# Sharing the second-key one-hot work between GpSimd and VectorE in the later half of the pair placement

A Trainium2 kernel in raw Bass, reviewed for correctness before it was run.

## The reference

~~~python
import jax, jax.numpy as jnp
from jax import lax
import numpy as np
import math
D_MODEL = 2048
BATCH = 1
SEQ = 256
DEPTH = 1
D_CONV = D_MODEL // 2
CONV_GROUPS = 16
CONV_WIDTH = 3
D_ATTN = D_MODEL - D_CONV
N_HEADS = 8
HEAD_DIM = D_ATTN // N_HEADS
D_MIX = D_CONV + D_ATTN
D_IN = 4 * D_CONV + 4 * D_ATTN
MOBA_BLOCK = 256
MOBA_TOPK = 3
Q_CHUNK = 64
EPS = 1e-6
def rms_norm(x, gain):
    xf = x.astype(jnp.float32)
    y = xf * lax.rsqrt(jnp.mean(xf * xf, axis=-1, keepdims=True) + EPS)
    return (y * gain.astype(jnp.float32)).astype(x.dtype)
def short_gated_conv(h, b_gate, c_gate, conv_w):
    seq = h.shape[1]
    u = c_gate * h
    u_pad = jnp.pad(u, ((0, 0), (CONV_WIDTH - 1, 0), (0, 0)))
    conv = u_pad[:, 0:seq] * conv_w[0]
    for tap in range(1, CONV_WIDTH):
        conv = conv + u_pad[:, tap:tap + seq] * conv_w[tap]
    return b_gate * conv
def moba_attention(q, k, v):
    bsz, n_heads, seq, hd = q.shape
    n_blocks = -(-seq // MOBA_BLOCK)
    pad = n_blocks * MOBA_BLOCK - seq
    k_pad = jnp.pad(k, ((0, 0), (0, 0), (0, pad), (0, 0)))
    v_pad = jnp.pad(v, ((0, 0), (0, 0), (0, pad), (0, 0)))
    k_blocks = k_pad.reshape(bsz, n_heads, n_blocks, MOBA_BLOCK, hd)
    v_blocks = v_pad.reshape(bsz, n_heads, n_blocks, MOBA_BLOCK, hd)
    k_mean = jnp.mean(k_blocks.astype(jnp.float32), axis=3)
    k_sel = min(MOBA_TOPK, n_blocks)
    scale = hd ** -0.5
    n_chunks = seq // Q_CHUNK
    q_chunks = q.reshape(bsz, n_heads, n_chunks, Q_CHUNK, hd).transpose(2, 0, 1, 3, 4)
    b_idx = jnp.arange(bsz)[:, None, None]
    h_idx = jnp.arange(n_heads)[None, :, None]
    block_ids = jnp.arange(n_blocks)
    slot_ids = jnp.arange(k_sel)
    key_offsets = jnp.arange(MOBA_BLOCK)
    def chunk_fn(args):
        ci, q_blk = args
        start = ci * Q_CHUNK
        own = start // MOBA_BLOCK
        q_pos = start + jnp.arange(Q_CHUNK)
        gate = jnp.einsum('bhqd,bhnd->bhqn', q_blk.astype(jnp.float32), k_mean)
        gate = jnp.where(block_ids < own, gate, -jnp.inf)
        _, sel = lax.top_k(gate, k_sel)
        sel_valid = slot_ids < own
        k_own = lax.dynamic_index_in_dim(k_blocks, own, axis=2, keepdims=False)
        v_own = lax.dynamic_index_in_dim(v_blocks, own, axis=2, keepdims=False)
        s_own = jnp.einsum('bhqd,bhkd->bhqk', q_blk, k_own).astype(jnp.float32) * scale
        k_pos = own * MOBA_BLOCK + key_offsets
        s_own = jnp.where(k_pos[None, :] <= q_pos[:, None], s_own, -jnp.inf)
        scores = []
        for slot in range(k_sel):
            k_g = k_blocks[b_idx, h_idx, sel[..., slot]]
            s = jnp.einsum('bhqd,bhqkd->bhqk', q_blk, k_g).astype(jnp.float32) * scale
            scores.append(jnp.where(sel_valid[slot], s, -jnp.inf))
        scores.append(s_own)
        probs = jax.nn.softmax(jnp.concatenate(scores, axis=-1), axis=-1).astype(v.dtype)
        out = jnp.einsum('bhqk,bhkd->bhqd', probs[..., k_sel * MOBA_BLOCK:], v_own)
        for slot in range(k_sel):
            v_g = v_blocks[b_idx, h_idx, sel[..., slot]]
            p_slot = probs[..., slot * MOBA_BLOCK:(slot + 1) * MOBA_BLOCK]
            out = out + jnp.einsum('bhqk,bhqkd->bhqd', p_slot, v_g)
        return out.astype(q.dtype)
    outs = lax.map(chunk_fn, (jnp.arange(n_chunks), q_chunks))
    return outs.transpose(1, 2, 0, 3, 4).reshape(bsz, n_heads, seq, hd)
def first_inputs(seed: int = 0) -> dict:
    key = jax.random.key(seed)
    ks = jax.random.split(key, 9)
    x = jax.random.normal(ks[0], (BATCH, SEQ, D_MODEL), jnp.float32)
    norm_gain = 1.0 + 0.1 * jax.random.normal(ks[1], (DEPTH, D_MODEL), jnp.float32)
    w_in = jax.random.normal(ks[2], (DEPTH, D_MODEL, D_IN), jnp.float32) * D_MODEL ** -0.5
    conv_w = jax.random.normal(ks[3], (DEPTH, CONV_WIDTH, D_CONV), jnp.float32) * CONV_WIDTH ** -0.5
    q_norm_gain = 1.0 + 0.1 * jax.random.normal(ks[4], (DEPTH, HEAD_DIM), jnp.float32)
    k_norm_gain = 1.0 + 0.1 * jax.random.normal(ks[5], (DEPTH, HEAD_DIM), jnp.float32)
    conv_out_gain = 1.0 + 0.1 * jax.random.normal(ks[6], (DEPTH, D_CONV), jnp.float32)
    attn_out_gain = 1.0 + 0.1 * jax.random.normal(ks[7], (DEPTH, D_ATTN), jnp.float32)
    w_out = jax.random.normal(ks[8], (DEPTH, D_MIX, D_MODEL), jnp.float32) * D_MIX ** -0.5
    return {"x": x, "norm_gain": norm_gain, "w_in": w_in, "conv_w": conv_w,
            "q_norm_gain": q_norm_gain, "k_norm_gain": k_norm_gain,
            "conv_out_gain": conv_out_gain, "attn_out_gain": attn_out_gain, "w_out": w_out}
def first_block(x, norm_gain, w_in, conv_w, q_norm_gain, k_norm_gain, conv_out_gain, attn_out_gain, w_out):
    bsz, seq, _ = x.shape
    split_points = [D_CONV, 2 * D_CONV, 3 * D_CONV, 4 * D_CONV,
                    4 * D_CONV + D_ATTN, 4 * D_CONV + 2 * D_ATTN, 4 * D_CONV + 3 * D_ATTN]
    for layer in range(DEPTH):
        h = rms_norm(x, norm_gain[layer])
        proj = jnp.einsum('bsd,de->bse', h, w_in[layer])
        h_conv, b_gate, c_gate, z_conv, q, k, v, z_attn = jnp.split(proj, split_points, axis=-1)
        y_conv = short_gated_conv(h_conv, b_gate, c_gate, conv_w[layer])
        y_conv = rms_norm(y_conv, conv_out_gain[layer]) * jax.nn.silu(z_conv)
        q = rms_norm(q.reshape(bsz, seq, N_HEADS, HEAD_DIM), q_norm_gain[layer]).transpose(0, 2, 1, 3)
        k = rms_norm(k.reshape(bsz, seq, N_HEADS, HEAD_DIM), k_norm_gain[layer]).transpose(0, 2, 1, 3)
        v = v.reshape(bsz, seq, N_HEADS, HEAD_DIM).transpose(0, 2, 1, 3)
        y_attn = moba_attention(q, k, v).transpose(0, 2, 1, 3).reshape(bsz, seq, D_ATTN)
        y_attn = rms_norm(y_attn, attn_out_gain[layer]) * jax.nn.silu(z_attn)
        y = jnp.concatenate([y_conv, y_attn], axis=-1)
        x = x + jnp.einsum('bse,ed->bsd', y, w_out[layer])
    return x
CONV_WIDTH_2 = D_MODEL // 2
CONV_KERNEL = 31
SSM_WIDTH = D_MODEL // 2
SSM_GROUP = 16
SSM_GROUPS = SSM_WIDTH // SSM_GROUP
SSM_STATE = 64
N_BRANCHES = 2
IN_WIDTH = 2 * CONV_WIDTH_2 + SSM_WIDTH + N_BRANCHES * D_MODEL
PEER_HEADS = 8
PEER_KEYS = 128
PEER_EXPERTS = PEER_KEYS * PEER_KEYS
PEER_QDIM = 256
PEER_HALF = PEER_QDIM // 2
PEER_TOPK = 16
PEER_TOKEN_BLOCK = 128
RMS_EPS = 1e-6
LN_EPS = 1e-5
DT_MIN = 1e-3
DT_MAX = 1e-1
def rmsnorm(x, g):
    xf = x.astype(jnp.float32)
    y = xf * lax.rsqrt(jnp.mean(xf * xf, axis=-1, keepdims=True) + RMS_EPS)
    return (y * g.astype(jnp.float32)).astype(x.dtype)
def layernorm(x, g, b):
    xf = x.astype(jnp.float32)
    mu = jnp.mean(xf, axis=-1, keepdims=True)
    var = jnp.mean(jnp.square(xf - mu), axis=-1, keepdims=True)
    y = (xf - mu) * lax.rsqrt(var + LN_EPS)
    return (y * g.astype(jnp.float32) + b.astype(jnp.float32)).astype(x.dtype)
def conformer_conv(a, w_dw, b_dw, ln_g, ln_b, w_pw):
    glu = a[..., :CONV_WIDTH_2] * jax.nn.sigmoid(a[..., CONV_WIDTH_2:])
    padded = jnp.pad(glu, ((0, 0), (CONV_KERNEL - 1, 0), (0, 0)))
    y = lax.conv_general_dilated(
        padded, w_dw.astype(glu.dtype)[:, None, :], window_strides=(1,), padding='VALID',
        dimension_numbers=('NWC', 'WIO', 'NWC'), feature_group_count=CONV_WIDTH_2)
    y = y + b_dw.astype(glu.dtype)
    y = jax.nn.silu(layernorm(y, ln_g, ln_b))
    return y @ w_pw
def s5_ssm(u, a_re, a_im, log_dt, b_re, b_im, c_re, c_im, d_skip, w_val, w_gate):
    bsz, seq, _ = u.shape
    uf = u.astype(jnp.float32)
    ug = uf.reshape(bsz, seq, SSM_GROUPS, SSM_GROUP)
    lam = lax.complex(a_re.astype(jnp.float32), a_im.astype(jnp.float32))
    dt = jnp.exp(log_dt.astype(jnp.float32))[:, None]
    lam_bar = jnp.exp(lam * dt)
    b_mat = lax.complex(b_re.astype(jnp.float32), b_im.astype(jnp.float32))
    b_bar = ((lam_bar - 1.0) / lam)[..., None] * b_mat
    bu = jnp.einsum('gph,bsgh->bsgp', b_bar, ug.astype(jnp.complex64))
    a_seq = jnp.broadcast_to(lam_bar[None, None], (1, seq, SSM_GROUPS, SSM_STATE))
    def combine(left, right):
        a_l, b_l = left
        a_r, b_r = right
        return a_r * a_l, a_r * b_l + b_r
    _, states = lax.associative_scan(combine, (a_seq, bu), axis=1)
    y = (jnp.einsum('ghp,bsgp->bsgh', c_re.astype(jnp.float32), jnp.real(states))
         - jnp.einsum('ghp,bsgp->bsgh', c_im.astype(jnp.float32), jnp.imag(states)))
    y = y.reshape(bsz, seq, SSM_WIDTH) + d_skip.astype(jnp.float32) * uf
    z = jax.nn.gelu(y).astype(u.dtype)
    return (z @ w_val) * jax.nn.sigmoid(z @ w_gate)
def peer(h, w_q, sub_keys, u_tab, v_tab):
    bsz, seq, d = h.shape
    tokens = h.reshape(bsz * seq // PEER_TOKEN_BLOCK, PEER_TOKEN_BLOCK, d)
    def block(xb):
        q = (xb @ w_q).reshape(PEER_TOKEN_BLOCK, PEER_HEADS, 2, PEER_HALF)
        s = jnp.einsum('thcd,hcnd->thcn', q, sub_keys).astype(jnp.float32)
        s_top, i_top = lax.top_k(s, PEER_TOPK)
        cand = s_top[:, :, 0, :, None] + s_top[:, :, 1, None, :]
        cand_idx = i_top[:, :, 0, :, None] * PEER_KEYS + i_top[:, :, 1, None, :]
        cand = cand.reshape(PEER_TOKEN_BLOCK, PEER_HEADS, PEER_TOPK * PEER_TOPK)
        cand_idx = cand_idx.reshape(PEER_TOKEN_BLOCK, PEER_HEADS, PEER_TOPK * PEER_TOPK)
        best, pos = lax.top_k(cand, PEER_TOPK)
        expert = jnp.take_along_axis(cand_idx, pos, axis=-1)
        gates = jax.nn.softmax(best, axis=-1).astype(xb.dtype)
        u_sel = u_tab[expert]
        v_sel = v_tab[expert]
        act = jax.nn.gelu(jnp.einsum('td,thkd->thk', xb, u_sel))
        return jnp.einsum('thk,thkd->td', gates * act, v_sel)
    out = lax.map(block, tokens)
    return out.reshape(bsz, seq, d)
def second_inputs(seed: int = 0) -> dict:
    key = jax.random.key(seed)
    ks = jax.random.split(key, 32)
    f32 = jnp.float32
    L, D = DEPTH, D_MODEL
    def nrm(k, shape, scale):
        return jax.random.normal(k, shape, f32) * scale
    n_idx = jnp.arange(SSM_STATE, dtype=f32)
    return {
        "x": nrm(ks[0], (BATCH, SEQ, D), 1.0),
        "norm_mix": 1.0 + nrm(ks[1], (L, D), 0.02),
        "w_in": nrm(ks[2], (L, D, IN_WIDTH), D ** -0.5),
        "b_gate": nrm(ks[3], (L, N_BRANCHES * D), 0.01),
        "conv_w_dw": nrm(ks[4], (L, CONV_KERNEL, CONV_WIDTH_2), CONV_KERNEL ** -0.5),
        "conv_b_dw": nrm(ks[5], (L, CONV_WIDTH_2), 0.01),
        "conv_ln_g": 1.0 + nrm(ks[6], (L, CONV_WIDTH_2), 0.02),
        "conv_ln_b": nrm(ks[7], (L, CONV_WIDTH_2), 0.01),
        "conv_w_out": nrm(ks[8], (L, CONV_WIDTH_2, D), CONV_WIDTH_2 ** -0.5),
        "ssm_a_re": -0.5 + nrm(ks[9], (L, SSM_GROUPS, SSM_STATE), 0.01),
        "ssm_a_im": math.pi * n_idx + nrm(ks[10], (L, SSM_GROUPS, SSM_STATE), 0.01),
        "ssm_log_dt": jax.random.uniform(ks[11], (L, SSM_GROUPS), f32, math.log(DT_MIN), math.log(DT_MAX)),
        "ssm_b_re": nrm(ks[12], (L, SSM_GROUPS, SSM_STATE, SSM_GROUP), (2.0 * SSM_GROUP) ** -0.5),
        "ssm_b_im": nrm(ks[13], (L, SSM_GROUPS, SSM_STATE, SSM_GROUP), (2.0 * SSM_GROUP) ** -0.5),
        "ssm_c_re": nrm(ks[14], (L, SSM_GROUPS, SSM_GROUP, SSM_STATE), (2.0 * SSM_STATE) ** -0.5),
        "ssm_c_im": nrm(ks[15], (L, SSM_GROUPS, SSM_GROUP, SSM_STATE), (2.0 * SSM_STATE) ** -0.5),
        "ssm_d": nrm(ks[16], (L, SSM_WIDTH), 1.0),
        "ssm_w_val": nrm(ks[17], (L, SSM_WIDTH, D), SSM_WIDTH ** -0.5),
        "ssm_w_gate": nrm(ks[18], (L, SSM_WIDTH, D), SSM_WIDTH ** -0.5),
        "w_out": nrm(ks[19], (L, D, D), D ** -0.5),
        "norm_ffn": 1.0 + nrm(ks[20], (L, D), 0.02),
        "peer_w_q": nrm(ks[21], (L, D, PEER_HEADS * PEER_QDIM), D ** -0.5),
        "peer_sub_keys": nrm(ks[22], (L, PEER_HEADS, 2, PEER_KEYS, PEER_HALF), PEER_HALF ** -0.5),
        "peer_u": nrm(ks[23], (L, PEER_EXPERTS, D), D ** -0.5),
        "peer_v": nrm(ks[24], (L, PEER_EXPERTS, D), PEER_HEADS ** -0.5),
        "norm_final": 1.0 + nrm(ks[25], (D,), 0.02),
    }
def second_block(x, norm_mix, w_in, b_gate, conv_w_dw, conv_b_dw, conv_ln_g, conv_ln_b, conv_w_out,
              ssm_a_re, ssm_a_im, ssm_log_dt, ssm_b_re, ssm_b_im, ssm_c_re, ssm_c_im, ssm_d,
              ssm_w_val, ssm_w_gate, w_out, norm_ffn, peer_w_q, peer_sub_keys, peer_u, peer_v,
              norm_final):
    bsz, seq, _ = x.shape
    for l in range(DEPTH):
        h = rmsnorm(x, norm_mix[l])
        proj = h @ w_in[l]
        conv_in = proj[..., :2 * CONV_WIDTH_2]
        ssm_in = proj[..., 2 * CONV_WIDTH_2:2 * CONV_WIDTH_2 + SSM_WIDTH]
        gate_in = proj[..., 2 * CONV_WIDTH_2 + SSM_WIDTH:]
        branch_conv = conformer_conv(conv_in, conv_w_dw[l], conv_b_dw[l], conv_ln_g[l], conv_ln_b[l], conv_w_out[l])
        branch_ssm = s5_ssm(ssm_in, ssm_a_re[l], ssm_a_im[l], ssm_log_dt[l], ssm_b_re[l], ssm_b_im[l],
                            ssm_c_re[l], ssm_c_im[l], ssm_d[l], ssm_w_val[l], ssm_w_gate[l])
        gates = jax.nn.sigmoid(gate_in + b_gate[l]).reshape(bsz, seq, N_BRANCHES, D_MODEL)
        merged = gates[:, :, 0, :] * branch_conv + gates[:, :, 1, :] * branch_ssm
        x = x + merged @ w_out[l]
        h = rmsnorm(x, norm_ffn[l])
        x = x + peer(h, peer_w_q[l], peer_sub_keys[l], peer_u[l], peer_v[l])
    return rmsnorm(x, norm_final)
def setup_inputs(seed=0):
    out = dict(first_inputs(seed))
    for name, value in second_inputs(seed + 1).items():
        if name != "x":
            out[name + "_2"] = value
    return out
def reference(
    x, norm_gain, w_in, conv_w, q_norm_gain, k_norm_gain, conv_out_gain, attn_out_gain, w_out,
    norm_mix_2, w_in_2, b_gate_2, conv_w_dw_2, conv_b_dw_2, conv_ln_g_2, conv_ln_b_2,
    conv_w_out_2, ssm_a_re_2, ssm_a_im_2, ssm_log_dt_2, ssm_b_re_2, ssm_b_im_2, ssm_c_re_2,
    ssm_c_im_2, ssm_d_2, ssm_w_val_2, ssm_w_gate_2, w_out_2, norm_ffn_2, peer_w_q_2,
    peer_sub_keys_2, peer_u_2, peer_v_2, norm_final_2,
):
    x = first_block(
        x, norm_gain, w_in, conv_w, q_norm_gain, k_norm_gain, conv_out_gain, attn_out_gain,
        w_out,
    )
    return second_block(
        x, norm_mix_2, w_in_2, b_gate_2, conv_w_dw_2, conv_b_dw_2, conv_ln_g_2, conv_ln_b_2,
        conv_w_out_2, ssm_a_re_2, ssm_a_im_2, ssm_log_dt_2, ssm_b_re_2, ssm_b_im_2, ssm_c_re_2,
        ssm_c_im_2, ssm_d_2, ssm_w_val_2, ssm_w_gate_2, w_out_2, norm_ffn_2, peer_w_q_2,
        peer_sub_keys_2, peer_u_2, peer_v_2, norm_final_2,
    )
_drawn_inputs = setup_inputs
def setup_inputs(seed=0):
    import zlib
    import numpy as np
    out = dict(_drawn_inputs(seed))
    spreads = {}
    factors = {'norm_mix_2': 3.772,
     'b_gate_2': 26.162,
     'conv_b_dw_2': 13.373,
     'conv_ln_g_2': 13.105,
     'conv_ln_b_2': 24.348,
     'ssm_a_re_2': 64.0,
     'ssm_a_im_2': 19.653,
     'ssm_log_dt_2': 20.602,
     'ssm_b_re_2': 31.662,
     'ssm_b_im_2': 31.44,
     'ssm_c_re_2': 32.6,
     'ssm_c_im_2': 30.749,
     'norm_final_2': 20.167,
     'norm_ffn_2': 13.841}
    for name, (base, spread) in spreads.items():
        noise = np.random.default_rng([zlib.crc32(name.encode()), seed]).standard_normal(out[name].shape)
        drawn = base * np.exp(spread * noise) if base else spread * noise
        out[name] = __import__('jax').numpy.asarray(drawn.astype(out[name].dtype))
    for name, factor in factors.items():
        out[name] = (out[name] * factor).astype(out[name].dtype)
    return out
~~~

## The kernel before

This version passed the check below.

Parts that the change does not touch are left out, as marked.

~~~python
from contextlib import ExitStack, contextmanager
import concourse.bass as bass
import concourse.mybir as mybir
F32 = mybir.dt.float32
F32R = mybir.dt.float32r
I32 = mybir.dt.int32
U32 = mybir.dt.uint32
BF16 = mybir.dt.bfloat16
ALU = mybir.AluOpType
ACT = mybir.ActivationFunctionType
AX_X = mybir.AxisListType.X
P = 128
T = 256
TT = T // P
D = 2048
KD = D // P
HALF = D // 2
KH = HALF // P
HEADS = 8
HEAD_DIM = P
EPS = 1e-6
LN_EPS = 1e-5
GROUPS, STATE, GCH = 64, 64, 16
PAIRS = GROUPS // 2
HPAIRS = PAIRS // 2
CHUNK = 16
CHUNKS = T // CHUNK
TAPS2 = 31
PEER_H, PEER_K, KEYS = 8, 16, 128
HEAD_PARTS = ((0, 1), (1, 2), (2, 3), (3, 5), (5, 8))
LATE_PARTS = ((0, 4), (4, 8))
SCORE_AFTER = [1, 4, 6, 8, 10, 12, 14, 15]
PICKS = PEER_H * PEER_K
KU = 8
UG = D - KU * P
CV = 1024
VG = D - CV
CBANKS = CV // 512
PRELOADED = (2, 3, 4)
QUERY_RING = [t for t in range(16) if t not in PRELOADED]
RING = 3
U_AT = len(QUERY_RING)
PAIR_SLABS = KEYS // 2
V_AT = U_AT + PAIR_SLABS
QUARTERS, QKEYS = 4, KEYS // 4
CLAIM = PAIR_SLABS // QUARTERS
BASE_ROWS, EARLY_ROWS, MORE_ROWS = 6, 4, 2
ROWS = BASE_ROWS + EARLY_ROWS + MORE_ROWS
EARLY_COUNT = 100
FIRST_ORDER = (6, 7, 8, 9, 0, 1, 2, 3, 4, 5)
LAST_ORDER = (4, 5, 0, 1)
LAST_ROWS = 8
LAST_AT = TT * PICKS - LAST_ROWS
FOUR_AT = LAST_AT - 2
LATE_ORDER = (10, 11, 0, 1, 2, 3, 4, 5)
def row_of(s):
    if s < EARLY_COUNT:
        return FIRST_ORDER[s % len(FIRST_ORDER)]
    if s < FOUR_AT:
        return (s - EARLY_COUNT) % BASE_ROWS
    if s < TT * PICKS:
        return LAST_ORDER[(s - FOUR_AT) % len(LAST_ORDER)]
    return LATE_ORDER[(s - TT * PICKS) % len(LATE_ORDER)]
ROW = [row_of(s) for s in range(2 * TT * PICKS)]
USES = [ROW[:s].count(ROW[s]) for s in range(len(ROW))]
U_USES = [ROW[:TT * PICKS].count(b) for b in range(ROWS)]
GROUP = 4
GROUPS_T = P // GROUP
CHUNK_T = 8
AHEAD, HELD = 6, 6
POOLED = list(range(GROUPS_T - 5))
DRAIN_SLABS = 3
SLAB = 2048
NSLAB = 4
NHIGH = 2
PSLOTS = 2
SQ = 4
TILE_IN = 0
TILE_OUT = TILE_IN + 64
TILE_IN2 = TILE_OUT + 16
TILE_GATE = TILE_IN2 + 24
TILE_CV = TILE_IN2 + 56
TILE_VG = TILE_CV + 16
TILE_OUT2 = TILE_VG + 32
TILE_WQ = TILE_OUT2 + 16
TILES = TILE_WQ + 16
PLAIN = 2
SPLIT_OUT = 64 - PLAIN
SPLIT_BRANCH = SPLIT_OUT + 15
SPLIT_GATE = SPLIT_BRANCH + 4 + 7
SPLIT_VG = SPLIT_GATE + 32
SPLIT_OUT2 = SPLIT_VG + 16
SPLIT_AT = 6
LOW_BY_DMA = (11, 13, 15, 17, 19, 21, 23)
BRANCH_SPLIT = (6, 7, 8, 9, *LOW_BY_DMA)
FIRST_BY_DMA = SPLIT_GATE - len(LOW_BY_DMA)
SPLIT_SLABS = [*range(PLAIN, 64), *range(65, 80), *(80 + t for t in BRANCH_SPLIT), *range(80 + 24, 80 + 56), *range(80 + 56 + 8, 80 + 56 + 8 + 32)]
SPLIT_TILES = [*range(TILE_IN + PLAIN, TILE_OUT), *range(TILE_OUT + 1, TILE_IN2), *(TILE_IN2 + t for t in BRANCH_SPLIT), *range(TILE_GATE, TILE_CV),
               *range(TILE_VG + 1, TILE_OUT2, 2), *range(TILE_OUT2, TILE_WQ)]
def lows_by_vector(i):
    return i + 1 if i < FIRST_BY_DMA else i + 1 - len(LOW_BY_DMA)
O_OUT, O_GATE, O_Z, O_OUT2 = KD, 2 * KD, 3 * KD, 3 * KD + KH
def split_in(t):
    return t - PLAIN
def split_tile(i):
    return SPLIT_TILES[i]
def split_tile_at(t):
    return SPLIT_TILES.index(t)
def split_slab(i):
    return SPLIT_SLABS[i]
Q0, K0, V0, ZA0, HC0, CG0, BG0, ZC0 = range(0, 64, 8)
GLU0, SIG0, SSM0, GA0, CONV0, LNSQ0 = 0, 8, 16, 24, 8, 56
def gb(n):
    return 40 + n if n < KH else n - KH
def val(u):
    return (8, 12, 48, 52)[u % 4]
BRANCH = [("glu", 0), ("sig", 0), ("glu", 1), ("sig", 1), *(("ssm", n) for n in range(4)),
          *((kind, n) for n in range(2, 8) for kind in ("glu", "sig")), *(("ssm", n) for n in range(4, 8))]
BRANCH_SLAB = {"glu": 0, "sig": KH, "ssm": 2 * KH}
BRANCH_SLOT = {"glu": GLU0, "sig": SIG0, "ssm": SSM0}
SUBT0 = 16
KEYS0 = 48
C_NORM, C_MIX, C_FFN, C_COUT, C_AOUT, C_CONV, C_QG, C_KG = 0, 16, 32, 48, 56, 64, 88, 89
C_GATE, C_CB, C_LNG, C_LNB, C_SKIP = 128, 160, 168, 176, 184
C_FINAL = 192
C_TAP = 256
LN_MEAN, LN_SQUARE, LN_VAR, LN_OUT = 19, 22, 23, 27
SSM_OUT, SSM_IN, SSM_OUT_CV = 1, 5, 13
LOW_LAGS = ((0, 6, 13, 19, 25), (3, 7, 12, 16, 20, 25, 29), (4, 9, 13, 17, 22, 26, 30))
LOW_STEPS = (1, 2, 3, 4, 6, 7, 8, 9, 10, 11, 12, 13, 15)
LAM_AFTER = 14
MAGIC = 12582912.0
class Chain:
    def __init__(self, eng, sem):
        self.eng, self.sem, self.n, self.base = eng, sem, 0, 0
    def step(self, ins):
        ins.then_inc(self.sem, 1)
        self.n += 1
    def wait(self, but=0):
        self.eng.wait_ge(self.sem, self.base + (self.n - but))
    def do(self, ins):
        self.step(ins)
        self.wait()
    @contextmanager
    def loop(self, start, end, steps):
        before = self.n
        with self.eng.Fori(start, end) as i:
            self.base, self.n = i * steps + (before - start * steps), 0
            yield i
            assert self.n == steps, (self.n, steps)
        self.base, self.n = 0, before + (end - start) * steps
def build(nc, d):
    ctx = ExitStack()
    with ctx:
        def sb(name, shape, dt=F32):
            return ctx.enter_context(nc.sbuf_tensor(name, shape, dt))
        def sem(name):
            return ctx.enter_context(nc.semaphore(name))
        with nc.sbuf_tensor("weight_low", [P, NSLAB, SLAB], F32R) as w_low, \
                nc.sbuf_tensor("operand_parts", [P, 2, KD, T], F32R) as o_parts, \
                nc.sbuf_tensor("weight_high", [P, NHIGH, SLAB], F32R) as w_high:
            pass
        with nc.sbuf_tensor("below_pairs", [P, NSLAB, SLAB], F32), nc.sbuf_tensor("pairs", [P, QUARTERS, T, QKEYS], F32) as pairs:
            pass
        w_raw = sb("weight_raw", [P, NSLAB, SLAB])
        opnd = sb("operand", [P, 2, KD, T])
        rows_high = sb("rows_high", [P, NHIGH, SLAB])
        slots = sb("slots", [P, 64, T])
        x_t = sb("residual_t", [P, KD, T])
        work = sb("work", [P, 8192])
        scan_ws = sb("scan_ws", [P, 3584])
        ident = sb("ident", [P, P])
        ones = sb("ones", [P, P])
        lam_f = sb("lam_f", [P, 4, PAIRS])
        small = sb("small", [P, 64])
        ps = ctx.enter_context(nc.psum_tensor("ps", [P, 8, 512], F32))
        norm_ws, params = scan_ws[:, 0:2048], scan_ws[:, 3072:3584]
        powers = scan_ws[:, 2048:3072].rearrange("p (c j r) -> p c j r", c=2, j=CHUNK)
        minus_im = scan_ws[:, 512:1024].rearrange("p (j r) -> p j r", j=CHUNK)
        crossed = scan_ws[:, 512:3584].rearrange("p (c x) -> p c x", c=2)[:, :, 0:CHUNK * PAIRS].rearrange("p c (j r) -> p c j r", j=CHUNK)
        slots_f = slots[:, :, :].rearrange("p a b -> p (a b)")
        x_f = x_t[:, :, :].rearrange("p a b -> p (a b)")
        op_a, op_b = opnd[:, 0], opnd[:, 1]
        o_low, o_high = o_parts[:, 0], o_parts[:, 1]
        normed_in = slots[:, 24:40, :]
        gained_in = slots[:, 8:24, :]
        gained_u = work[:, 0:KU * T].rearrange("p (k t) -> p k t", k=KU)
        gained_g = slots[:, 24 + KU:24 + KD, :]
        ln_rstd = norm_ws[:, 256:512]
        skip_diag = norm_ws[:, 0:512].rearrange("p (a b) -> p a b", a=4)
        def conv_out(t, n=1):
            return slots[:, 56 + t:56 + t + n, :] if t < KH else op_b[:, t:t + n, :]
        def slot(s, n=1):
            if isinstance(s, int):
                return slots_f[:, s * T:(s + n) * T]
            return slots_f[:, bass.ds(s * T, n * T)]
        sdev, rstd = norm_ws[:, 0:512], norm_ws[:, 512:1024]
        sq_acc = norm_ws[:, 256:512]
        sq = norm_ws[:, 1024:2048].rearrange("p (a b) -> p a b", a=SQ)
        eps_c, ln_eps_c = small[:, 0:1], small[:, 1:2]
        att_nmax, att_max, att_sum, att_rsum = small[:, 2:4], small[:, 4:6], small[:, 6:8], small[:, 8:10]
        out_parts, out_ss, out_sd, out_rs = small[:, 54:58], small[:, 10:12], small[:, 12:14], small[:, 14:16]
        token_sd, token_rs = scan_ws[:, 0:16], small[:, 60:62]
        head_sum, head_rs = small[:, 24:32], small[:, 32:40]
        minus_key, one_c = small[:, 62:63], small[:, 63:64]
        out_cols = small[:, 16:24].rearrange("p (t c) -> p t c", t=TT)
        att_qk, att_v = work[:, 0:512], work[:, 512:768]
        att_vtok = work[:, 768:1024].rearrange("p (a b) -> p a b", a=2)
        att_s, att_p, att_pt = work[:, 1024:1408], work[:, 1408:1792], work[:, 1792:2176]
        b_nat = work[:, 2176:3200].rearrange("p (c r h) -> p c r h", c=2, r=PAIRS)
        mask = work[:, 3200:3584]
        b_diag = work[:, 4096:6144].rearrange("p (c r h) -> p c r h", c=2, r=PAIRS)
        xs = work[:, :].rearrange("p (j c r k) -> p j c r k", j=CHUNK, c=2, r=HPAIRS)
        h_tok = norm_ws[:, 0:TT * UG].rearrange("p (a b) -> p a b", a=TT)
        y_tok = norm_ws[:, 0:TT * VG].rearrange("p (a b) -> p a b", a=TT)
        ssm_raw = slots_f[:, 56 * T:56 * T + 3 * PAIRS].rearrange("p (a b) -> p a b", a=3)
        ssm_tmp = slots_f[:, 58 * T:58 * T + 10 * PAIRS].rearrange("p (a b) -> p a b", a=10)
        x_sq = work[:, 0:4 * T].rearrange("p (a b) -> p a b", a=4)
        bt = slots_f[:, 56 * T:64 * T].rearrange("p (c a b) -> p c a b", c=2, a=KH)
        ct = slots_f[:, 48 * T:56 * T].rearrange("p (c a b) -> p c a b", c=2, a=KH)
        subt = slots_f[:, SUBT0 * T:(SUBT0 + 8) * T].rearrange("p (a b) -> p a b", a=16)
        key_f = slots_f[:, KEYS0 * T:64 * T]
        key_s = key_f.rearrange("p (t a b) -> p t a b", t=TT, a=16)
        w_q_early = [work[:, 2048 * (n + 1):2048 * (n + 2)] for n in range(len(PRELOADED))]
        tk = x_f[:, 0:2048]
        tk_s, tk_if = tk[:, 0:256], tk[:, 256:512]
        tk_iu = tk[:, 512:768].bitcast(U32)
        tk_cand, tk_best = tk[:, 768:1024], tk[:, 1024:1152]
        tk_pos, tk_hi, tk_lo = (tk[:, 1152 + 128 * n:1280 + 128 * n].bitcast(U32) for n in range(3))
        tk_hif, tk_lof = (tk[:, 1536 + 128 * n:1664 + 128 * n] for n in range(2))
        onehot = x_f[:, 2048:3072]
        first_key, second_key = x_f[:, 3072:3328], x_f[:, 3328:3584]
        second_half = x_f[:, 3584:3840].bitcast(BF16)[:, 0:TT * PICKS]
        keep = w_raw[:, NSLAB - 1, :]
        picks = keep[:, 0:256].bitcast(U32)
        gates, dots, pick_w = keep[:, 256:512], keep[:, 512:768], keep[:, 768:1024]
# ... lines 237 to 300 left out
        chosen, chosen_summed = sem("chosen"), sem("chosen_summed")
        whole_turned, dots_ready, gelu_ready, w_ready, w_turned = (
            sem(n) for n in ("whole_turned", "dots_ready", "gelu_ready", "w_ready", "w_turned"))
        pair_ready, pair_done, pair_copied = sem("pair_ready"), sem("pair_done"), sem("pair_copied")
        gathered = [sem(f"gathered{n}") for n in range(ROWS)]
        row_free = [sem(f"row_free{n}") for n in range(ROWS)]
        block_done, x_turned, x_added = sem("block_done"), sem("x_turned"), sem("x_added")
        y_ready, out_squared, out_added, out_rooted, normed, stored = (
            sem(n) for n in ("y_ready", "out_squared", "out_added", "out_rooted", "normed", "stored"))
        half_squared, gain_applied, rs_ready, scaled = (sem(n) for n in ("half_squared", "gain_applied", "rs_ready", "scaled"))
        def freed(n):
            return n + PSLOTS
        M_B = 0
        M_TOK, M_S = [M_B + 4, M_B + 5], []
        TOKENS = [(t, g) for t in range(TT) for g in range(KU // 4, 4)]
        def tokens_after(n):
            return (2, 3) if n == 3 else ()
        for n in range(16):
            for u in tokens_after(n):
                M_TOK.append(M_B + 4 + len(M_TOK) + len(M_S))
            if n in SCORE_AFTER:
                M_S.append(M_B + 4 + len(M_TOK) + len(M_S))
        block = ctx.enter_context(nc.Block())
        @block.sync
        def _(sp):
            for g in range(4):
                sp.dma_start(x_t[:, 4 * g:4 * g + 4, :], d["x"][:, 4 * g:4 * g + 4, :]).then_inc(x_in[g], 16)
            w_in, w_out, w_in2, w_val, w_gate, w_cv, w_out2, w_q = (d[n] for n in (
                "w_in", "w_out", "w_in_2", "ssm_w_val_2", "ssm_w_gate_2", "conv_w_out_2", "w_out_2", "peer_w_q_2"))
            def load(w, slab, last_tile):
                at = len(slab_ends)
                if at >= NSLAB:
                    sp.wait_ge(proj_done, slab_ends[at - NSLAB])
                sp.dma_start(w_raw[:, at % NSLAB, :], w[slab]).then_inc(raw_landed[at % NSLAB], 16)
                slab_ends.append(last_tile)
            slab_ends = []
            for t in range(32):
                if t == NSLAB:
                    sp.dma_start(b_nat, d["ssm_b"]).then_inc(b_in, 16)
                load(w_in, 4 * KH + t, TILE_IN + t + 1)
            for part in (0, 2, 1, 3):
                for t in range(KH):
                    load(w_in, part * KH + t, TILE_IN + len(slab_ends) + 1)
            for t in range(16):
                load(w_out, t, TILE_OUT + t + 1)
                if t == 8:
                    sp.wait_ge(y_final, 1 + KH)
                    sp.dma_start(ct, d["ssm_c"]).then_inc(c_in, 16)
            for t, (kind, n) in enumerate(BRANCH):
                load(w_in2, BRANCH_SLAB[kind] + n, TILE_IN2 + t + 1)
            for t in range(32):
                load(w_in2, 3 * KH + t, TILE_GATE + t + 1)
            for j in range(8):
                load(w_cv, j, TILE_CV + 2 * j + 2)
            for u in range(8):
                for m, w in enumerate((w_val, w_gate)):
                    load(w, u, TILE_VG + 4 * u + 2 * m + 2)
            for t in range(4):
                load(w_out2, t, TILE_OUT2 + t + 1)
            sp.wait_ge(merged, KD)
            sp.dma_start(subt, d["peer_sub_keys_2"]).then_inc(subk_in, 16)
            for t in range(4, 16):
                load(w_out2, t, TILE_OUT2 + t + 1)
                if t in (8, 10, 12):
                    n = (t - 8) // 2
                    sp.dma_start(w_q_early[n], w_q[PRELOADED[n]]).then_inc(q_landed[n], 16)
            def load_tail(n, src):
                sp.dma_start(w_raw[:, n % RING, :], src).then_inc(tail_landed[n % RING], 16)
            for n, t in enumerate(QUERY_RING):
                sp.wait_ge(proj_done, TILE_OUT2 + 13 + n if n < RING else TILE_WQ + QUERY_RING[n - RING] + 1)
                load_tail(n, w_q[t])
                if n == RING - 1:
                    sp.wait_ge(proj_freed, freed(TILE_OUT2 + 16))
                    sp.dma_start(d["x_kept"], x_f).then_inc(x_kept, 16)
            for s in range(PAIR_SLABS):
                if s < RING:
                    sp.wait_ge(proj_done, TILE_WQ + QUERY_RING[U_AT + s - RING] + 1)
                else:
                    sp.wait_ge(u_done, s - RING + 1)
                load_tail(U_AT + s, d["peer_u_dense"][s])
                if s in (24, 40):
                    t = (24, 40).index(s)
                    sp.wait_ge(second_ready, t + 1)
                    sp.dma_start(d["second_kept"][t], second_half[:, t * PICKS:(t + 1) * PICKS]).then_inc(second_kept, 16)
            for s in range(PAIR_SLABS):
                if s < RING:
                    sp.wait_ge(u_done, PAIR_SLABS + s - RING + 1)
                else:
                    sp.wait_ge(v_done, s - RING + 1)
                load_tail(V_AT + s, d["peer_v_dense"][s])
                if s == CLAIM + RING:
                    sp.wait_ge(x_kept, 16)
                    sp.dma_start(pairs_f[:, 0:4096], d["x_kept"]).then_inc(x_back_in, 16)
            def store(t, part):
                cols = slice(part * 512, (part + 1) * 512)
                sp.dma_start(d["out"][0, t * P:(t + 1) * P, cols], y_out[:, t, cols]).then_inc(stored, 16)
            for part in range(4):
                sp.wait_ge(normed, part + 1)
                store(0, part)
            for n in range(2):
                sp.wait_ge(scaled, n + 1)
                store(1, n)
                sp.wait_ge(normed, 4 + n + 1)
                store(1, CBANKS + n)
            sp.wait_ge(stored, 16 * 4 * TT)
        @block.gpsimd
        def _(pool):
            nc.gpsimd.memset(ident[:, :], 0.0).then_inc(consts_set, 1)
            nc.gpsimd.memset(ones[:, :], 1.0).then_inc(consts_ready, 1)
            pool.wait_ge(consts_set, 1)
            nc.gpsimd.affine_select(out=ident[:, :], in_=ident[:, :], compare_op=ALU.not_equal, fill=1.0, base=0,
                                    pattern=[[-1, P]], channel_multiplier=1).then_inc(consts_ready, 1)
            nc.gpsimd.memset(mask, 0.0).then_inc(mask_set, 1)
            pool.wait_ge(mask_set, 1)
            for lo in (0, 2 * P):
                nc.gpsimd.affine_select(out=mask[:, lo:lo + P], in_=mask[:, lo:lo + P], compare_op=ALU.is_ge,
                                        fill=-3.0e38, base=0, pattern=[[-1, P]],
                                        channel_multiplier=1).then_inc(mask_ready, 1)
            for n, t in enumerate(LOW_BY_DMA):
                i = FIRST_BY_DMA + n
                kind, m = BRANCH[t]
                pool.wait_ge(minus_high, n + 1)
                nc.gpsimd.dma_start(w_high[:, i % NHIGH, :], d["w_in_2"][BRANCH_SLAB[kind] + m],
                                    accum_op=ALU.add).then_inc(low_landed[i % NHIGH], 16)
            pool.wait_ge(merged, KD)
            nc.gpsimd.iota(iota_key, pattern=[[1, KEYS]], base=0, channel_multiplier=0,
                           allow_small_or_imprecise_dtypes=True).then_inc(iota_ready, 1)
            nc.gpsimd.iota(minus_key, pattern=[[0, 1]], base=0, channel_multiplier=-1,
                           allow_small_or_imprecise_dtypes=True).then_inc(iota_ready, 1)
            nc.gpsimd.memset(one_c, 1.0).then_inc(iota_ready, 1)
            part_of = {first * PEER_K: n + 1 for n, (first, last) in enumerate(HEAD_PARTS)} \
                | {PICKS + first * PEER_K: len(HEAD_PARTS) + n + 1 for n, (first, last) in enumerate(LATE_PARTS)}
            for g in range(TT * PICKS):
                if g in part_of:
                    pool.wait_ge(picks_ready, part_of[g])
                b = ROW[g]
                if USES[g] > 0:
                    pool.wait_ge(row_free[b], USES[g])
                elif b < BASE_ROWS:
                    pool.wait_ge(proj_done, TILE_WQ + PRELOADED[b // 2] + 1)
                nc.gpsimd.indirect_dma_start(
                    rows[b], None, d["peer_u_rows"], bass.IndirectOffsetOnAxis(ap=picks[:, g:g + 1], axis=0),
                ).then_inc(gathered[b], 16)
            def value_row(g):
                s = TT * PICKS + g
                b = ROW[s]
                if USES[s] > 0:
                    pool.wait_ge(row_free[b], USES[s])
                if g < len(LATE_ORDER):
                    if b >= BASE_ROWS:
                        pool.wait_ge(u_done, PAIR_SLABS)
                    elif b in (2, 3):
                        pool.wait_ge(chosen, TT * GROUPS_T)
                    elif b in (4, 5):
                        pool.wait_ge(pair_done, TT * GROUPS_T)
                nc.gpsimd.indirect_dma_start(
                    rows[b], None, d["peer_v_rows"], bass.IndirectOffsetOnAxis(ap=picks[:, g:g + 1], axis=0),
                ).then_inc(gathered[b], 16)
            for g in range(2):
                value_row(g)
            pool.wait_ge(keys_copied, TT)
            for n, g in enumerate(POOLED):
                if g == 8:
                    for early in (2, 3):
                        value_row(early)
                elif g == GROUPS_T + 2:
                    for early in (4, 5):
                        value_row(early)
                if g < 2:
                    pool.wait_ge(row_free[5], U_USES[5])
                else:
                    if g == 2:
                        for b in LAST_ORDER:
                            pool.wait_ge(row_free[b], U_USES[b])
                    else:
                        pool.wait_ge(pair_done, g - 2)
                    pool.wait_ge(pair_ready, g - 1)
                for a in range(GROUP):
                    tok = GROUP * g + a
                    ins = nc.gpsimd.tensor_scalar(second_hot[g % 3][:, a, :], iota_key, second_t[:, tok:tok + 1], None, ALU.is_equal)
                ins.then_inc(second_hot_ready, 1)
            for g in range(4 if POOLED[-1] < GROUPS_T else 6, TT * PICKS):
                value_row(g)
        @block.tensor
        def _(pe):
            slabs = []
            def tile(tile0, t, operand, order=None, ready=None, between=None):
                kts = operand.shape[1]
                per = SLAB // kts // P
                n = t % per
                if n == 0:
                    pe.wait_ge(raw_landed[len(slabs) % NSLAB], 16 * (len(slabs) // NSLAB + 1))
                    slabs.append(tile0 + t)
                w = w_raw[:, (len(slabs) - 1) % NSLAB, :].rearrange("p (k n) -> p k n", k=kts)[:, :, n * P:(n + 1) * P]
                pe.wait_ge(proj_freed, tile0 + t + 1)
                order = list(range(kts)) if order is None else order
                for k in order:
                    if ready is not None:
                        pe.wait_ge(*ready(k))
                    mm = nc.tensor.matmul(ps_p[:, t % PSLOTS, :], w[:, k, :], operand[:, k, :], start=(k == order[0]),
                                          stop=(k == order[-1]))
                    if between is not None and k == 7:
                        between()
                mm.then_inc(proj_done, 1)
            def split_product(i, sub=0, kts=KD, order=None, ready=None, place=lambda k: k):
                per = SLAB // kts // P
                t = split_tile(i) - (per - 1) + sub
                if sub == 0:
                    slabs.append(t)
                at = split_slab(i) % NSLAB
                by_dma = FIRST_BY_DMA <= i < SPLIT_GATE
                parts = (w_low[:, at, :], w_high[:, i % NHIGH, :]) if by_dma else (w_high[:, i % NHIGH, :], w_low[:, at, :])
                high, low = (w.rearrange("p (k n) -> p k n", k=kts)[:, :, sub * P:(sub + 1) * P] for w in parts)
                out = ps_p[:, (t - TILE_IN) % PSLOTS, :]
                order = list(range(kts)) if order is None else order
                pe.wait_ge(w_high_ready, i + 1)
                pe.wait_ge(proj_freed, t + 1)
                for k in order:
                    if ready is not None:
                        pe.wait_ge(o_low_ready, ready(k))
                    nc.tensor.matmul(out, high[:, k, :], o_high[:, place(k), :], start=(k == order[0]), stop=False)
                    nc.tensor.matmul(out, high[:, k, :], o_low[:, place(k), :], start=False, stop=False)
                if by_dma:
                    pe.wait_ge(low_landed[i % NHIGH], 16 * ((i - FIRST_BY_DMA) // NHIGH + 1))
                else:
                    pe.wait_ge(w_low_ready, lows_by_vector(i))
                for k in order:
                    mm = nc.tensor.matmul(out, low[:, k, :], o_high[:, place(k), :], start=False, stop=(k == order[-1]))
                mm.then_inc(proj_done, 1)
            def wide_product(i, order=None, ready=None, place=lambda k: k):
                t = split_tile(i)
                slabs.append(t)
                high = w_high[:, i % NHIGH, :].rearrange("p (k n) -> p k n", k=KD)
                low = w_low[:, split_slab(i) % NSLAB, :].rearrange("p (k n) -> p k n", k=KD)
                out = ps_w[:, t % PSLOTS]
                order = list(range(KD)) if order is None else order
                pe.wait_ge(w_high_ready, i + 1)
                pe.wait_ge(proj_freed, t + 1)
                for k in order:
                    if ready is not None:
                        pe.wait_ge(o_low_ready, ready(k))
                    nc.tensor.matmul(out, high[:, k, :], o_parts[:, :, place(k), :], start=(k == order[0]), stop=False)
                pe.wait_ge(w_low_ready, lows_by_vector(i))
                for k in order:
                    mm = nc.tensor.matmul(out[:, 1, :], low[:, k, :], o_high[:, place(k), :], start=False, stop=(k == order[-1]))
                mm.then_inc(proj_done, 1)
            def out_product(t, order, ready):
                pe.wait_ge(raw_landed[len(slabs) % NSLAB], 16 * (len(slabs) // NSLAB + 1))
                w = w_raw[:, len(slabs) % NSLAB, :].rearrange("p (k n) -> p k n", k=KD)
                slabs.append(t)
                pe.wait_ge(proj_freed, t + 1)
                for k in order:
                    pe.wait_ge(y_final, ready(k))
                    src = HC0 + k if k < KH else Q0 + k - KH
                    mm = nc.tensor.matmul(ps_p[:, t % PSLOTS, :], w[:, k, :], slot(src), start=(k == order[0]), stop=(k == order[-1]))
                mm.then_inc(proj_done, 1)
            def wide_pair(i, early, ready, place):
                parts = []
                for j in range(2):
                    t = split_tile(i + j)
                    slabs.append(t)
                    parts.append((t, w_high[:, (i + j) % NHIGH, :].rearrange("p (k n) -> p k n", k=KD),
                                  w_low[:, split_slab(i + j) % NSLAB, :].rearrange("p (k n) -> p k n", k=KD), ps_w[:, t % PSLOTS]))
                for first, last in ((0, early), (early, KD)):
                    for j, (t, high, low, out) in enumerate(parts):
                        if first == 0:
                            pe.wait_ge(w_high_ready, i + j + 1)
                            pe.wait_ge(proj_freed, t + 1)
                        for k in range(first, last):
                            if j == 0:
                                pe.wait_ge(o_low_ready, ready(k))
                            nc.tensor.matmul(out, high[:, k, :], o_parts[:, :, place(k), :], start=(k == 0), stop=False)
                for j, (t, high, low, out) in enumerate(parts):
                    pe.wait_ge(w_low_ready, lows_by_vector(i + j))
                    for k in range(KD):
                        mm = nc.tensor.matmul(out[:, 1, :], low[:, k, :], o_high[:, place(k), :], start=False, stop=(k == KD - 1))
                    mm.then_inc(proj_done, 1)
            def keep_clock(n):
                for _ in range(n):
                    nc.tensor.matmul(ps_s[:, 0:P], ones[:, :], ident[:, :], start=True, stop=True)
            def misc_bank(m, first):
                pe.wait_ge(misc_freed, m if first else m - 1)
                return ps_m[:, m % 2, :]
            def sum_square(n, count, q0, r):
                if n == 0 and r > 1:
                    pe.wait_ge(rooted, r - 1)
                pe.wait_ge(squared, q0 + n + 1)
                nc.tensor.matmul(ps_n[:, 0:T], ones[:, :], sq[:, n % SQ, :], start=(n == 0),
                                 stop=(n == count - 1), skip_group_check=True).then_inc(sq_summed, 1)
            def sum_residual(q0, r):
                pe.wait_ge(rooted, r - 1)
                pe.wait_ge(sq_summed, q0 + KD)
                nc.tensor.matmul(ps_n[:, 0:T], ones[:, :], sq_acc, start=True, stop=True, skip_group_check=True).then_inc(acc_summed, 1)
            pe.wait_ge(consts_ready, 2)
            keep_clock(10)
            for n in [*range(0, 8, 2), *range(8, KD)]:
                if n < 8:
                    pe.wait_ge(x_paired, n // 2 + 1)
                elif n < 12:
                    pe.wait_ge(squared, n + 1)
                else:
                    pe.wait_ge(x_squared, n - 11)
                nc.tensor.matmul(ps_n[:, 0:T], ones[:, :], sq[:, n % SQ, :] if n < 12 else x_sq[:, n - 12, :], start=(n == 0),
                                 stop=(n == KD - 1), skip_group_check=True).then_inc(sq_summed, 2 if n < 8 else 1)
            for t in range(24):
                if t < PLAIN:
                    tile(TILE_IN, t, gained_in, ready=(lambda k: (gained, k + 1)) if t == 0 else None)
                else:
                    wide_product(split_in(t), ready=(lambda k: k + 1) if t == PLAIN else None)
            for head in range(HEADS):
                if head == 0:
                    wide_product(split_in(24))
                pe.wait_ge(rooted, head + 1)
                pe.wait_ge(head_squared, head * 2 + 2)
                nc.tensor.matmul(ps_n, ones[:, :], norm_ws[:, 1024:1536], start=True, stop=True).then_inc(head_summed, 1)
                for t in range(1 if head == 0 else 0, 2):
                    wide_product(split_in(24 + 4 * head + t))
                pe.wait_ge(v_copied, head + 1)
                pe.wait_ge(out_ready, head + 1)
                for j in range(2):
                    tr = nc.tensor.transpose(ps_o[:, j * P:(j + 1) * P], att_v[:, j * P:(j + 1) * P], ident[:, :])
                tr.then_inc(v_turned, 1)
                pe.wait_ge(qk_ready, head * 2 + 2)
                nc.tensor.matmul(ps_s[:, 0:P], att_qk[:, 0:P], att_qk[:, T:T + P], start=True, stop=True)
                nc.tensor.matmul(ps_s[:, P:3 * P], att_qk[:, P:T], att_qk[:, T:2 * T], start=True,
                                 stop=True).then_inc(scores_done, 1)
                wide_product(split_in(24 + 4 * head + 2))
                pe.wait_ge(probs_ready, head * 2 + 2)
                for j in range(3):
                    tr = nc.tensor.transpose(ps_pt[:, j * P:(j + 1) * P], att_p[:, j * P:(j + 1) * P], ident[:, :])
                tr.then_inc(probs_turned, 1)
# ... lines 632 to 810 left out
            def place(g):
                pe.wait_ge(pair_ready, g + 1)
                if g in POOLED:
                    pe.wait_ge(second_hot_ready, POOLED.index(g) + 1)
                if g > 1:
                    pe.wait_ge(pair_copied, g - 1)
# ... lines 817 to 1278 left out
        def _(dve):
# ... lines 1280 to 1766 left out
            def place(g):
                if g > 1:
                    dve.wait_ge(pair_done, g - 1)
                for a in range(GROUP):
                    tok = GROUP * g + a
                    ins = v.tensor_scalar(first_hot[:, g % 2, a, :], iota_key, first_t[:, tok:tok + 1], weight_t[:, tok:tok + 1], ALU.is_equal, ALU.mult)
                if g in POOLED:
                    ins.then_inc(pair_ready, 1)
                else:
# ... lines 1776 to 1898 left out
_DIRECT = ["w_in", "w_out", "w_in_2", "conv_w_out_2", "ssm_w_val_2", "ssm_w_gate_2", "w_out_2", "peer_w_q_2"]
_IN_SLABS = ("w_in", "w_out", "w_in_2", "conv_w_out_2", "ssm_w_val_2", "ssm_w_gate_2", "w_out_2", "peer_w_q_2")
# ... lines 1901 to 1931 left out
def kernel(**inputs):
# ... lines 1933 to 1940 left out
    for name, a in laid_out.items():
        a = np.ascontiguousarray(a)
        arrays[f"in_{name}"] = a
        aps[name] = nc.dram_tensor(f"in_{name}", a.shape, mybir.dt.from_np(a.dtype), kind="ExternalInput").ap()
    aps["out"] = nc.dram_tensor("out_y", (1, T, D), F32, kind="ExternalOutput").ap()
    aps["x_kept"] = nc.dram_tensor("x_kept", (P, KD * T), F32, kind="Internal").ap()
    aps["second_kept"] = nc.dram_tensor("second_kept", (TT, P, PICKS), BF16, kind="Internal").ap()
# ... lines 1948 to 1951 left out
~~~

## The change

In the placement stage each group of four tokens needs a weighted one-hot of the first keys and a plain one-hot of the second keys. GpSimd built the second ones only for groups 0 to 26, and VectorE built both for all later groups. The change also gives GpSimd every odd group from 33 to 63, so that the two engines share the second token block. The early gather of value rows 4 and 5 moves to group 35, a group that the new list contains.

~~~diff
--- before.py
+++ after.py
@@ -67,9 +67,9 @@
 GROUP = 4
 GROUPS_T = P // GROUP
 CHUNK_T = 8
 AHEAD, HELD = 6, 6
-POOLED = list(range(GROUPS_T - 5))
+POOLED = list(range(GROUPS_T - 5)) + list(range(GROUPS_T + 1, TT * GROUPS_T, 2))
 DRAIN_SLABS = 3
 SLAB = 2048
 NSLAB = 4
 NHIGH = 2
@@ -462,9 +462,9 @@
             for n, g in enumerate(POOLED):
                 if g == 8:
                     for early in (2, 3):
                         value_row(early)
-                elif g == GROUPS_T + 2:
+                elif g == GROUPS_T + 3:
                     for early in (4, 5):
                         value_row(early)
                 if g < 2:
                     pool.wait_ge(row_free[5], U_USES[5])
~~~

## The check

The check is the build for the chip, then a run in the instruction-level simulator with its race detector on. The run must end, and the outputs must be finite and agree with the reference within bounds. The ways it can end:

A. it passes
B. a data race: two accesses to the same memory (SBUF, PSUM or DRAM) that nothing orders, a PSUM bank conflict among them
C. a semaphore race: a wait that different increments can meet, or an increment or clear that is not ordered with a wait and can change what the wait sees
D. deadlock or hang: instructions wait on each other for ever, whether the build finds the cycle, the simulator stops, or the run times out
E. NaN or inf turns up in an output or on the way
F. wrong values: finite, but they differ from the reference by more than the check allows
G. a read of memory that was never written or still holds another tile's data, or an access out of bounds
H. the build refuses the kernel: no space, an operand or instruction that the hardware rules do not allow, or a check of the builder such as low-precision accumulation
I. the chip stops the program with an error

## The review, before the run

**The list and its users.** `GROUPS_T` is 32, so `POOLED` becomes 0..26 plus 33, 35, ..., 63. That is 27 + 16 = 43 groups.
- GpSimd increments `second_hot_ready` once per listed group, in list order.
- TensorE waits with `POOLED.index(g) + 1`: group 33 waits for 28 and group 63 for 43. Counts and order agree, and one engine makes all the increments.
- In the visible part of its `place`, VectorE raises `pair_ready` right after the first one-hot for a listed group. The other branch is left out, but groups 27 to 63 already ran through it.

**Reuse of `second_hot[g % 3]`.** This is the main race suspect, because GpSimd and VectorE now alternate as writers.
- The previous owner of a slot is group g-3. GpSimd waits `pair_done, g - 2`, which means groups 0..g-3 are finished. For g=33, slot 0 last held group 30, and the wait for 31 covers it.
- VectorE waits `pair_done, g - 1` before its group, which is stricter. Group 36 rewrites slot 0 after group 33, and 35 completions cover that.
- The neighbours in flight, such as 34 on VectorE and 35 on GpSimd, use slots 1 and 2.
- Writes by either engine reach the other through `pair_ready` or `second_hot_ready`, then TensorE, then `pair_done`. This assumes the hidden VectorE branch also uses `g % 3`, as TensorE's reads must.

**`first_hot[:, g % 2]`** is still written only by VectorE under the same wait. It is safe.

**Inputs for the later tokens.** GpSimd now reads `second_t` up to column 255. The loop is preceded by `pool.wait_ge(keys_copied, TT)`, which by its count covers both token blocks. `iota_key` is GpSimd's own constant.

**Value rows.**
- Rows 0 and 1 are issued before the loop, 2 and 3 at g=8, and 4 and 5 at g=35.
- `POOLED[-1]` is now 63, so the tail starts at 6. Every row is issued once and in the same order, so `USES` and `gathered` stay right.
- Had the trigger stayed at `GROUPS_T + 2` = 34, rows 4 and 5 would have been skipped. 35 is in the list.
- Those two gathers fill buffers 2 and 3 with the same `row_free` and `chosen` waits as before. They only come later in GpSimd's stream, so no ordering is lost.
- Buffers 4 and 5 still wait for all 64 `pair_done`.

**Deadlock.** This place deserves the least trust.
- At g=33 GpSimd needs `pair_done` 31 and `pair_ready` 32, that is, group 30 finished and group 31's one-hots written. None of these are GpSimd's to supply, since 27..31 belong to VectorE.
- It then blocks on `chosen` 64 before building group 35. Placing group 32 needs the second block's weights, which need that block's dots, so all the choosing should precede it. `chosen` should not depend on group 35.
- At g=35 it needs `pair_done` 33 and `pair_ready` 34. These come from groups 32 and 33, whose one-hots do not depend on group 35. By induction, each odd group needs only earlier groups.
- At g=63 it needs 61 and 62, and the tail then waits for 64.
- The remaining danger is a hidden consumer of value row 4 or 5 that runs before group 31 is placed. Formerly those gathers needed only group 26's waits and `chosen`; now they also need group 31. `AHEAD, HELD = 6, 6` fits choosing six groups ahead and holding six placements back (26 interleaved plus six). It does not suggest early value-row use, but the bodies are not shown.

**Numerics and legality.** Same `is_equal` operation, operands and output buffers as groups 0..26. GpSimd touches no PSUM here. Exact one-hots give the same products. The Trainium skill's SBUF page describes a lock on the port pair shared by VectorE and GpSimd; that costs time, not correctness.

Chances: A 85%, B 4%, C 1%, D 7%, E 0.5%, F 1%, G 1%, H 0.5%, I 0%.

Forecast: A

## The result

The version passed the check. It also gave the right result on a Trainium2 chip.

## An earlier try

An earlier version of this change deadlocked:

~~~text
DeadlockException: Deadlock detected!
simulate(): machine quiescent with 18 timeline(s) still parked — deadlock:
  core 0 I-15338: parked on DeviceAcquire { device: Engine { engine: Activation, component: WAIT_STAGE }, role: OTHER, parts: DeviceParts { mask: 65535, mode: 0 } }
  core 0 I-15338: parked on SemWait { wait: SyncWait { sync_type: semaphore, id: 242, ant_name: Some("y_ready"), wait_mode: sem_ge_imm, wait_value: Some(1), wait_reg: None }, receive_overhead_ns: 8 }
  core 0 I-15340: parked on DeviceAcquire { device: Engine { engine: Activation, component: WAIT_STAGE }, role: OTHER, parts: DeviceParts { mask: 65535, mode: 0 } }
  core 0 I-15341: parked on DeviceAcquire { device: Engine { engine: Activation, component: WAIT_STAGE }, role: OTHER, parts: DeviceParts { mask: 65535, mode: 0 } }
  core 0 I-15343: parked on DeviceAcquire { device: Engine { engine: Activation, component: WAIT_STAGE }, role: OTHER, parts: DeviceParts { mask: 65535, mode: 0 } }
  core 0 I-15345: parked on DeviceAcquire { device: Engine { engine: Activation, component: WAIT_STAGE }, role: OTHER, parts: DeviceParts { mask: 65535, mode: 0 } }
[cut]
~~~

From that version to this one:

~~~diff
--- before.py
+++ after.py
@@ -457,19 +457,19 @@
                     rows[b], None, d["peer_v_rows"], bass.IndirectOffsetOnAxis(ap=picks[:, g:g + 1], axis=0),
                 ).then_inc(gathered[b], 16)
             for g in range(2):
                 value_row(g)
             pool.wait_ge(keys_copied, TT)
             for n, g in enumerate(POOLED):
                 if g == 8:
                     for early in (2, 3):
                         value_row(early)
-                elif g == GROUPS_T + 2:
+                elif g == GROUPS_T + 3:
                     for early in (4, 5):
                         value_row(early)
                 if g < 2:
                     pool.wait_ge(row_free[5], U_USES[5])
                 else:
                     if g == 2:
                         for b in LAST_ORDER:
                             pool.wait_ge(row_free[b], U_USES[b])
                     else:
~~~

## Which parts matter

Each of these was run through the same check:

- the change without its part at lines 71 to 71 (from `POOLED = list(range(GROUPS_T - 5))`) of the kernel before: passed the check
- the change without its part at lines 466 to 466 (from `elif g == GROUPS_T + 2:`) of the kernel before: deadlocked ("DeadlockException: Deadlock detected! / simulate(): machine quiescent with 18 timeline(s) still parked — deadlock: /   core 0 I-15338: parked on DeviceAcquire { device: Engine { engine: Activation, component: WAIT_STAGE }, role: OTHER, parts: DeviceParts { mask: 65535, mode: 0 } }")

## Why

The version passed the simulator check with the race detector on, and it gave the right result on the chip. The two edits are coupled, and the shown runs separate them.

**Value rows 4 and 5.**
- GpSimd issues value rows from three places: rows 0 and 1 before the loop, rows 2 to 5 inside it, and the rest in `for g in range(4 if POOLED[-1] < GROUPS_T else 6, TT * PICKS)`.
- With the longer list `POOLED[-1]` is 63, so the tail starts at 6. Rows 4 and 5 then depend wholly on the `elif` in the loop.
- The loop visits 0..26 and then 33, 35, ..., 63. `GROUPS_T + 3` is 35, which is listed, so the branch runs once.

**The small slip.** With the branch at `GROUPS_T + 2`, which is 34, it never runs and no place issues rows 4 and 5.
- By `LATE_ORDER` those rows use buffers 2 and 3. `ROW` and `USES` still count them.
- Buffer 2 has 34 uses in the U phase: 10 from `FIRST_ORDER` and 24 from the cycle of six.
- In code order GpSimd passes the skipped row 4 and goes on to row 12, the next on buffer 2. There it waits for `row_free[2]` to reach 35, and the thirty-fifth freeing belongs to row 4.
- Row 4 never arrives, so its consumer cannot free the buffer. GpSimd waits for the consumer, and the consumer waits for a gather that GpSimd's program does not contain.

The earlier try and the run with only the second edit removed, which are the same program, both deadlocked. The tool shows Activation parked on `y_ready` at value 1. That fits an output stage that is never fed, but the printed part of the message does not show GpSimd's own wait; that wait and the links between the value-row consumer and `y_ready` are inferred.

The run without the list edit passed. There `POOLED[-1]` is 26, the tail starts at 4 and the branch at 35 is dead, so each row is still issued once.

**Slots of `second_hot`.**
- `second_hot[g % 3]` now has alternating writers in the later half. Its previous use is group g-3.
- GpSimd waits `pool.wait_ge(pair_done, g - 2)`, which covers groups 0 to g-3. VectorE waits `dve.wait_ge(pair_done, g - 1)`, one group more.
- A GpSimd wait looser by one would let it overwrite the slot of a group still being placed (not run).

**Counts of `second_hot_ready`.** GpSimd increments it once per listed group and TensorE waits `POOLED.index(g) + 1`. Group 33 therefore waits for 28 and group 63 for 43, the length of the list. A wait on `g + 1` would work for 0..26 and never be met at 63 (not run).

**No cycle in the later half.** At an odd g GpSimd needs `pair_done` g-2 and `pair_ready` g-1. Those cover groups up to g-3 and g-2, all earlier than g. At 35 it also waits for `chosen` 64 before building that group's one-hots. The passing run shows that this count is reached without group 35.

**What the evidence does not settle.** How much time the sharing saves is not shown. Nor do the runs say how far the branch could move beyond 35.

## On a chip

A simulator pass leaves open how GpSimd and VectorE delay each other when they build one-hots at the same time; the Trainium skill's page on SBUF describes an exclusive lock on the port pair they share, in which the loser waits. The chip run gave the right result, and nothing shown gives its timing.

## The review in hindsight

The forecast of A was right. The deciding step was "Had the trigger stayed at `GROUPS_T + 2` = 34, rows 4 and 5 would have been skipped. 35 is in the list." It was taken together with the start of the tail at 6. The earlier try and the left-out run kept the trigger at 34 with the longer list, and both deadlocked, which agrees with it.

One detail is loose. The review speaks of a consumer that runs "before group 31 is placed" and says the gathers "also need group 31". Before the branch at 35, GpSimd has waited for `pair_done` 31 and `pair_ready` 32. That is group 30 placed and group 31's one-hots written, not group 31 placed. The forecast did not depend on it.

The review called deadlock the least trusted area and gave it 7%. That fits an area in which a neighbouring version did hang.

## What to carry to other kernels

When a list that drives a loop gains gaps, look for every test inside the loop against a fixed member, and check that the member is still in the list. Check also any code after the loop whose start depends on the list's last entry, and count that each piece of work is issued exactly once. Use counts taken from a static table still include a skipped piece, so the hang can show far away, on another engine's semaphore.
